# A change to a kernel

A Trainium2 kernel in raw Bass. Each change is traced through the code before it is run; then its result is given, and at the end why.

## The inputs

From the reference program:

~~~python
D_MODEL = 2048
BATCH = 1
SEQ = 256
DEPTH = 1
CHUNK = 64
MIX_WIDTH = D_MODEL
GLA_HEADS = 4
GLA_DV = MIX_WIDTH // 2 // GLA_HEADS
GLA_DK = GLA_DV // 2
GLA_GATE_RANK = 16
GLA_TAU = 16.0
RET_HEADS = 4
RET_DV = MIX_WIDTH // 2 // RET_HEADS
RET_DK = RET_DV
ROPE_BASE = 10000.0
PEER_HEADS = 8
PEER_NKEYS = 128
PEER_N = PEER_NKEYS * PEER_NKEYS
PEER_QDIM = 256
PEER_TOPK = 16
PEER_TOKEN_BLOCK = 128
LN_EPS = 1e-5
DEEPNORM_ALPHA = (2 * DEPTH) ** 0.25
DEEPNORM_BETA = (8 * DEPTH) ** -0.25
PROJ_SIZES = (GLA_HEADS * GLA_DK, GLA_HEADS * GLA_DK, GLA_HEADS * GLA_DV, GLA_HEADS * GLA_DV, GLA_GATE_RANK,
              RET_HEADS * RET_DK, RET_HEADS * RET_DK, RET_HEADS * RET_DV, RET_HEADS * RET_DV)
PROJ_COLS = sum(PROJ_SIZES)
VALUE_SLOTS = (2, 7)
kernel_name = "hybrid_gla_retention_peer_block"
_drawn_inputs = setup_inputs
def setup_inputs(seed: int = 0) -> dict:
    key = jax.random.key(seed)
    ks = jax.random.split(key, 16)
    f32 = jnp.float32
    def nrm(k, shape, scale):
        return jax.random.normal(k, shape, f32) * scale
    col_scale = jnp.concatenate([jnp.full((n,), DEEPNORM_BETA if i in VALUE_SLOTS else 1.0, f32)
                                 for i, n in enumerate(PROJ_SIZES)])
    return {
        "x": nrm(ks[0], (BATCH, SEQ, D_MODEL), 1.0),
        "w_in": nrm(ks[1], (DEPTH, D_MODEL, PROJ_COLS), D_MODEL ** -0.5) * col_scale,
        "w_gla_gate_up": nrm(ks[2], (DEPTH, GLA_GATE_RANK, GLA_HEADS * GLA_DK), GLA_GATE_RANK ** -0.5),
        "b_gla_gate": nrm(ks[3], (DEPTH, GLA_HEADS * GLA_DK), 0.1),
        "gla_norm_g": 1.0 + nrm(ks[4], (DEPTH, GLA_HEADS * GLA_DV), 0.02),
        "ret_norm_g": 1.0 + nrm(ks[5], (DEPTH, RET_HEADS * RET_DV), 0.02),
        "w_out": nrm(ks[6], (DEPTH, MIX_WIDTH, D_MODEL), MIX_WIDTH ** -0.5 * DEEPNORM_BETA),
        "ln1_g": 1.0 + nrm(ks[7], (DEPTH, D_MODEL), 0.02),
        "ln1_b": nrm(ks[8], (DEPTH, D_MODEL), 0.02),
        "w_peer_q": nrm(ks[9], (DEPTH, D_MODEL, PEER_HEADS * PEER_QDIM), D_MODEL ** -0.5),
        "peer_subkeys": nrm(ks[10], (DEPTH, PEER_HEADS, 2, PEER_NKEYS, PEER_QDIM // 2), (PEER_QDIM // 2) ** -0.5),
        "peer_u": nrm(ks[11], (DEPTH, PEER_N, D_MODEL), D_MODEL ** -0.5),
        "peer_v": nrm(ks[12], (DEPTH, PEER_N, D_MODEL), DEEPNORM_BETA),
        "ln2_g": 1.0 + nrm(ks[13], (DEPTH, D_MODEL), 0.02),
        "ln2_b": nrm(ks[14], (DEPTH, D_MODEL), 0.02),
    }
def setup_inputs(seed=0):
    import zlib
    import numpy as np
    out = dict(_drawn_inputs(seed))
    spreads = {}
    factors = {'gla_norm_g': 3.24, 'ret_norm_g': 3.302, 'ln2_g': 2.781, 'ln2_b': 2.788}
    for name, (base, spread) in spreads.items():
        noise = np.random.default_rng([zlib.crc32(name.encode()), seed]).standard_normal(out[name].shape)
        drawn = base * np.exp(spread * noise) if base else spread * noise
        out[name] = jnp.asarray(drawn.astype(out[name].dtype))
    for name, factor in factors.items():
        out[name] = (out[name] * factor).astype(out[name].dtype)
    return out
~~~

## The kernel

This version passes the check below. Parts that the changes do not touch are left out, as marked.

~~~python
import numpy as np
from contextlib import ExitStack
import concourse.bass as bass
from concourse import mybir
F32 = mybir.dt.float32
F32R = mybir.dt.float32r
U32 = mybir.dt.uint32
ALU = mybir.AluOpType
ACT = mybir.ActivationFunctionType
AX = mybir.AxisListType
P = 128
T, D = 256, 2048
TT, KT = T // P, D // P
CH = 64
NCH = T // CH
GH, GDK, GDV = 4, 128, 256
RH, RDK, RDV = 4, 256, 256
RANK = 16
PH, NK, TOPK = 8, 128, 16
COL = 512
EPS = 1e-5
ALPHA = 2 ** 0.25
LOW = -3.0e38
GQ, GV, GLR = 0, 1024, 3072
RQ, RV = GLR + RANK, GLR + RANK + 2048
A_END, B_END, O_END, Q_END = 6, 14, 18, 22
LEVELS = 6
SLOT = (0, 2, 1)
LOG_GAMMA = np.log(1.0 - 2.0 ** (-5.0 - np.arange(RH, dtype=np.float32))).astype(np.float32)
CHUNK_DECAY = np.exp(LOG_GAMMA * CH).astype(np.float32)
KEEP = {"ident": P, "iota": P, "iota16": TOPK}
MIX = {"cos": T, "sin": T, "scan": T, "masks": (LEVELS + 1) * P, "dintra": RH * P, "qdec": RH * T, "kdec": RH}
def constants():
    c = {}
    c["ident"] = np.eye(P, dtype=np.float32)
    c["iota"] = np.broadcast_to(np.arange(P, dtype=np.float32), (P, P))
    c["iota16"] = np.broadcast_to(np.arange(TOPK, dtype=np.float32), (P, TOPK))
    half = RDK // 2
    inv = np.float32(10000.0) ** (-np.arange(half, dtype=np.float32) / np.float32(half))
    ang = np.arange(T, dtype=np.float32)[None, :] * inv.astype(np.float32)[:, None]
    c["cos"], c["sin"] = np.cos(ang), np.sin(ang)
    t = np.arange(T)
    c["scan"] = np.broadcast_to((t % CH != 0).astype(np.float32), (P, T))
    m, n = np.meshgrid(np.arange(P), np.arange(P), indexing="ij")
    masks = [(m // (CH >> l) == n // (CH >> l)) & (m // (CH >> (l + 1)) != n // (CH >> (l + 1))) for l in range(LEVELS)]
    c["masks"] = np.concatenate([*masks, m == n], axis=1)
    same = m // CH == n // CH
    scale = np.float32(RDK ** -0.5)
    c["dintra"] = np.concatenate([np.where(same, np.exp(g * np.abs(m - n).astype(np.float32)), 0) * scale for g in LOG_GAMMA], axis=1)
    i = (t % CH).astype(np.float32)
    c["qdec"] = np.concatenate([np.broadcast_to(np.exp(g * (i + 1)), (P, T)) for g in LOG_GAMMA], axis=1)
    c["kdec"] = np.stack([np.exp(g * (CH - 1 - i[:P])) * scale for g in LOG_GAMMA], axis=1)
    pack = lambda names: np.ascontiguousarray(np.concatenate([c[k].astype(np.float32) for k in names], axis=1))
    return pack(KEEP), pack(MIX)
def build(nc, x, w_in, w_up, b_gate, gla_g, ret_g, w_out, ln1_g, ln1_b, w_q, subkeys, peer_u, peer_v,
          ln2_g, ln2_b, keep_c, mix_c, out):
    ctx = ExitStack()
    with ctx:
        sem = lambda name: ctx.enter_context(nc.semaphore(name))
        base = -(-nc.sbuf_base // 64) * 64
        K = 1024
        def at(name, off, shape, dt=F32):
            return nc.alloc_sbuf_tensor_at(name, shape, dt, offset=base + off)
        BIG, HT, WRK, CST = 0, 128 * K, 160 * K, 200 * K
        act_w = at("act_w", BIG, [P, P, T])
        xT_hi, xT_lo = at("xT_hi", HT, [P, KT, T], F32R), at("xT_lo", HT + 16 * K, [P, KT, T], F32R)
# ... lines 67 to 80 left out
        small = at("small", CST + 5 * K, [P, 256])
        keepc = at("keepc", CST, [P, sum(KEEP.values())])
        HL = BIG + 32 * K
# ... lines 84 to 100 left out
        scores = at("scores", BIG + 80 * K, [P, TT, 2 * PH, NK])
        scores2 = at("scores2", BIG, [P, TT, 2 * PH, NK])
        cand = at("cand", BIG + 16 * K, [P, TT * PH, TOPK * TOPK])
        cand2 = at("cand2", BIG + 32 * K, [P, TT * PH, TOPK * TOPK])
        pick = at("pick", BIG + 48 * K, [P, TT * PH * TOPK, TOPK])
        vals = at("vals", BIG + 112 * K, [P, TT, 2 * PH, TOPK])
        idx_u = at("idx_u", BIG + 114 * K, [P, TT, 2 * PH, TOPK], U32)
        idx_f = at("idx_f", BIG + 116 * K, [P, TT, PH, 2, TOPK])
        tops = at("tops", BIG + 118 * K, [P, TT * PH, TOPK])
        sel_u = at("sel_u", BIG + 119 * K, [P, TT * PH, TOPK], U32)
        sel_ab = at("sel_ab", BIG + 120 * K, [P, 2, TT * PH, TOPK], U32)
        sel_f = at("sel_f", BIG + 122 * K, [P, 2, TT * PH, TOPK])
        ijg = at("ijg", BIG + 124 * K, [P, 3, TT, P])
        ijgT = at("ijgT", CST + 2 * K, [P, 3, T])
        u_raw = at("u_raw", WRK, [P, 2, 4 * COL])
        u_t = at("u_t", WRK + 16 * K, [P, 2, 8 * P])
        u_hi = at("u_hi", WRK + 24 * K, [P, 2, 8 * P], F32R)
        u_lo = at("u_lo", WRK + 32 * K, [P, 2, 8 * P], F32R)
        hot_j = at("hot_j", WRK, [P, 2, 4, P])
        hot_i = at("hot_i", WRK + 4 * K, [P, 2, 4, P])
# ... lines 121 to 128 left out
        h1_dram = nc.dram_tensor("h1_dram", [T, D], F32, kind="Internal").ap()
        def cols(tensor, table, name):
            off = 0
            for k, n in table.items():
                if k == name:
                    return tensor[:, off:off + n]
                off += n
        ident = cols(keepc, KEEP, "ident")
        iota = cols(keepc, KEEP, "iota")
        iota16 = cols(keepc, KEEP, "iota16")
# ... lines 139 to 142 left out
        rstd = small[:, 136:152]
# ... lines 144 to 146 left out
        gmax = small[:, 200:216]
        wup_sb = wup[0:RANK, :]
        glrT = at("glrT", CST + 2 * K, [P, T])
        ps = ctx.enter_context(nc.psum_tensor("ps", [P, 8, 512], F32))
        def bank(i, n=1):
            return ps[:, i:i + n, :].rearrange("p a b -> p (a b)")
# ... lines 153 to 165 left out
        sk_in, sk_mm, sk_sb, score_mm, score_sb = (sem(n) for n in ("sk_in", "sk_mm", "sk_sb", "score_mm", "score_sb"))
        soft_d, soft_e, ijg_done, ijg_mm, ijg_sb = (sem(n) for n in ("soft_d", "soft_e", "ijg_done", "ijg_mm", "ijg_sb"))
        u_in = [sem("u_in0"), sem("u_in1")]
        uhalf_free, uhi_done, ulo_done, uparts_free, uacc_free = (
            sem(n) for n in ("uhalf_free", "uhi_done", "ulo_done", "uparts_free", "uacc_free"))
        hot_done, spread_mm, spread_free = sem("hot_done"), sem("spread_mm"), sem("spread_free")
# ... lines 172 to 178 left out
        u_rows = peer_u[0].rearrange("(i b l) (q d) -> i q l b d", b=4, l=32, q=4)
        v_rows = peer_v[0].rearrange("(i j) d -> i j d", j=P)
        def raw_count(g):
            return 16 * (g + 1) if not isinstance(g, int) or g < O_END else 16 * O_END + 64 * (g + 1 - O_END)
        block = ctx.enter_context(nc.Block())
        @block.sync
        def _(sp):
# ... lines 186 to 193 left out
            def load(g, w, col):
                for kq in range(4):
                    sp.wait_ge(raw_free, 4 * g + kq + 1)
                    sp.dma_start(raw[:, kq, :].rearrange("p (k n) -> p k n", k=4),
                                 w_rows(w, kq)[:, :, bass.ds(col, COL)]).then_inc(raw_in[kq], 16)
# ... lines 199 to 227 left out
            sp.sem_inc(uhalf_free, 4)
            sp.wait_ge(h1_out, 16)
            sp.wait_ge(tr_lo, 24)
            with sp.Fori(0, P // 2) as ii:
                for s in range(2):
                    sp.wait_ge(uhalf_free, ii * 4 + 2 * s + 2)
                    for q in range(4):
                        sp.dma_start(u_raw[32 * q:32 * q + 32, s, :].rearrange("p (b d) -> p b d", b=4),
                                     u_rows[bass.ds(ii * 2 + s, 1), q].rearrange("i l b d -> l (i b) d")).then_inc(u_in[s], 16)
            sp.sem_inc(vraw_free, 4)
            sp.wait_ge(uparts_free, 2 + 2 * P)
# ... lines 239 to 250 left out
        def act_transposed(act, use):
            for c in range(KT // 2):
                q = use * 8 + c
                act.wait_ge(tr_done, q + 1)
                act.activation(xT_hi[:, 2 * c:2 * c + 2, :].rearrange("p a b -> p (a b)"), bank(4 + c % 4), ACT.Copy).then_inc(tr_hi, 1)
        def silu_sb_of(s):
            return silu_sb[:, :, s * K:(s + 1) * K]
        @block.scalar
        def _(act):
# ... lines 260 to 264 left out
            def hi_step(g, kq):
                act.wait_ge(raw_in[kq], raw_count(g))
                act.wait_ge(parts_free, 4 * g + kq + 1)
                act.activation(w_hi[:, kq % 2, :], raw[:, kq, :], ACT.Copy).then_inc(hi_done, 1)
            def evac_n(g, par, dst, tile):
                act.wait_ge(parts_free, 2 + 4 * (g + 1))
                act.activation(dst[:, bass.ds(tile, 4), :], bank(2 * par, 2).rearrange("p (a b) -> p a b", a=4), ACT.Copy).then_inc(acc_free, 1)
            def evac_t(g, par, col):
                act.wait_ge(parts_free, 2 + 4 * (g + 1))
                act.activation(proj_t[:, :, bass.ds(col, COL)], ps[:, 2 * par:2 * par + 2, :], ACT.Copy).then_inc(acc_free, 1)
            def group_n(g, par, dst, g0, evac=True):
                for kq in range(4):
                    hi_step(g, kq)
                    if kq == 0 and evac:
                        evac_n(g - 1, 1 - par, dst, 4 * (g - 1 - g0))
            def group_t(g, par, evac=True):
                for kq in range(4):
                    hi_step(g, kq)
                    if kq == 0 and evac:
                        evac_t(g - 1, 1 - par, (g - 1 - A_END) * COL)
# ... lines 285 to 340 left out
            for a in range(TT):
                act.wait_ge(score_mm, a + 1)
                act.activation(scores[:, a].rearrange("p a b -> p (a b)"), bank(4 * a, 4), ACT.Copy).then_inc(score_sb, 1)
            act.wait_ge(soft_d, 1)
            act.activation(tops[:], tops[:], ACT.Exp).then_inc(soft_e, 1)
            act.wait_ge(ijg_mm, 1)
            act.activation(ijgT[:].rearrange("p a b -> p (a b)"), bank(0, 2)[:, 0:3 * T], ACT.Copy).then_inc(ijg_sb, 1)
            def gelu(i, par):
                act.wait_ge(uparts_free, 2 * i + 4)
                act.activation(act_w[:, bass.ds(i, 1), :].rearrange("p a t -> p (a t)"), bank(par)[:, 0:T], ACT.Gelu).then_inc(uacc_free, 1)
            def u_tile(i, par, evac=True):
                for f in range(2):
                    act.wait_ge(uhalf_free, 4 + 2 * i + f + 1)
                    act.wait_ge(uparts_free, 2 * i + f + 1)
                    act.activation(u_hi[:, f, :], u_t[:, f, :], ACT.Copy).then_inc(uhi_done, 1)
                    if f == 0 and evac:
                        gelu(i - 1, 1 - par)
            u_tile(0, 0, evac=False)
            u_tile(1, 1)
            with act.Fori(1, P // 2) as ii:
                for s in range(2):
                    u_tile(ii * 2 + s, s)
            gelu(P - 1, 1)
            act.wait_ge(spread_free, 2 + T // 4)
# ... lines 365 to 397 left out
        def _(dve):
# ... lines 399 to 402 left out
            def lo_step(g, kq):
                dve.wait_ge(hi_done, 4 * g + kq + 1)
                dve.tensor_tensor(w_lo[:, kq % 2, :], raw[:, kq, :], w_hi[:, kq % 2, :].bitcast(F32), ALU.subtract).then_inc(raw_free, 1)
# ... lines 406 to 559 left out
            for a in range(TT):
                dve.wait_ge(score_sb, a + 1)
                for r in range(2 * PH):
                    dve.max(vals[:, a, r, 0:8], scores[:, a, r, :])
            dve.drain()
            for a in range(TT):
                for r in range(2 * PH):
                    dve.max_index(idx_u[:, a, r, 0:8], vals[:, a, r, 0:8], scores[:, a, r, :])
                    dve.match_replace(scores2[:, a, r, :], vals[:, a, r, 0:8], scores[:, a, r, :], LOW)
            dve.drain()
            for a in range(TT):
                for r in range(2 * PH):
                    dve.max(vals[:, a, r, 8:16], scores2[:, a, r, :])
            dve.drain()
            for a in range(TT):
                for r in range(2 * PH):
                    dve.max_index(idx_u[:, a, r, 8:16], vals[:, a, r, 8:16], scores2[:, a, r, :])
            for a in range(TT):
                v = vals[:, a].rearrange("p (h s) k -> p h s k", s=2)
                for h in range(PH):
                    dve.tensor_tensor(cand[:, a * PH + h, :].rearrange("p (a b) -> p a b", a=TOPK),
                                      v[:, h, 0, :].unsqueeze(2).to_broadcast([P, TOPK, TOPK]),
                                      v[:, h, 1, :].unsqueeze(1).to_broadcast([P, TOPK, TOPK]), ALU.add)
            dve.drain()
            dve.tensor_copy(idx_f[:].rearrange("p a h s k -> p (a h s k)"), idx_u[:].rearrange("p a r k -> p (a r k)"))
            for n in range(TT * PH):
                dve.max(tops[:, n, 0:8], cand[:, n, :])
            dve.drain()
            for n in range(TT * PH):
                dve.max_index(sel_u[:, n, 0:8], tops[:, n, 0:8], cand[:, n, :])
                dve.match_replace(cand2[:, n, :], tops[:, n, 0:8], cand[:, n, :], LOW)
            dve.drain()
            for n in range(TT * PH):
                dve.max(tops[:, n, 8:16], cand2[:, n, :])
            dve.drain()
            for n in range(TT * PH):
                dve.max_index(sel_u[:, n, 8:16], tops[:, n, 8:16], cand2[:, n, :])
            dve.tensor_copy(gmax[:], tops[:, :, 0])
            dve.drain()
            dve.tensor_tensor(tops[:], tops[:], gmax[:].unsqueeze(2).to_broadcast([P, TT * PH, TOPK]), ALU.subtract).then_inc(soft_d, 1)
            dve.tensor_scalar(sel_ab[:, 0], sel_u[:], 4, None, ALU.logical_shift_right)
            dve.tensor_scalar(sel_ab[:, 1], sel_u[:], 15, None, ALU.bitwise_and)
            dve.drain()
            dve.tensor_copy(sel_f[:], sel_ab[:])
            dve.drain()
            for s in range(2):
                if s:
                    dve.drain()
                dve.tensor_tensor(pick[:], sel_f[:, s].rearrange("p n k -> p (n k)").unsqueeze(2).to_broadcast([P, TT * P, TOPK]),
                                  iota16.unsqueeze(1).to_broadcast([P, TT * P, TOPK]), ALU.is_equal)
                dve.drain()
                for n in range(TT * PH):
                    p4 = pick[:, n * TOPK:(n + 1) * TOPK, :]
                    dve.tensor_tensor(p4, p4, idx_f[:, n // PH, n % PH, s, :].unsqueeze(1).to_broadcast([P, TOPK, TOPK]), ALU.mult)
                dve.drain()
                dve.tensor_reduce(ijg[:, s].rearrange("p a k -> p (a k)"), pick[:], AX.X, ALU.add)
            dve.wait_ge(soft_e, 1)
            dve.tensor_reduce(gmax[:], tops[:], AX.X, ALU.add)
            dve.drain()
            dve.reciprocal(rstd[:], gmax[:])
            dve.drain()
            dve.tensor_tensor(ijg[:, 2].rearrange("p a (h k) -> p (a h) k", k=TOPK), tops[:],
                              rstd[:].unsqueeze(2).to_broadcast([P, TT * PH, TOPK]), ALU.mult).then_inc(ijg_done, 1)
            def u_transpose(ii, s, f):
                if f == 0:
                    dve.wait_ge(u_in[s], ii * 64 + 64)
                if not (isinstance(ii, int) and 2 * s + f < 2):
                    dve.wait_ge(ulo_done, ii * 4 + 2 * s + f - 1)
                src = u_raw[:, s, :].rearrange("p (b f l) -> p b f l", b=4, l=32)[:, :, 8 * f:8 * f + 8, :]
                dst = u_t[:, f, :].rearrange("p (f b l) -> p b f l", f=8, b=4)
                for b in range(4):
                    ins = dve.transpose(dst[:, b], src[:, b])
                ins.then_inc(uhalf_free, 1)
            def u_low(half, f):
                dve.wait_ge(uhi_done, half + 1)
                ins = dve.tensor_tensor(u_lo[:, f, :], u_t[:, f, :], u_hi[:, f, :].bitcast(F32), ALU.subtract)
                ins.then_inc(ulo_done, 1)
            def u_tile(ii, s, first=False):
                for f in range(2):
                    u_transpose(ii, s, f)
                    if not (first and f == 0):
                        u_low(ii * 4 + 2 * s + f - 1, 1 - f)
            u_tile(0, 0, first=True)
            u_tile(0, 1)
            with dve.Fori(1, P // 2) as ii:
                for s in range(2):
                    u_tile(ii, s)
            u_low(2 * P - 1, 1)
            dve.wait_ge(ijg_sb, 1)
            dve.wait_ge(uacc_free, 2 + P)
            grid = act_w[:].rearrange("p i t -> p t i")
            def hot(tg, r):
                dve.wait_ge(spread_mm, 2 * tg + r + 1)
                for k in range(4):
                    t = bass.ds(tg * 8 + (4 * r + k), 1)
                    dve.tensor_scalar(hot_j[:, r, k, :], iota, ijgT[:, 1, t], None, ALU.is_equal)
                    ins = dve.tensor_scalar(hot_i[:, r, k, :], iota, ijgT[:, 0, t], ijgT[:, 2, t], ALU.is_equal, ALU.mult)
                ins.then_inc(hot_done, 1)
            def spread(tg, r, q):
                dve.wait_ge(spread_mm, 2 + q + 1)
                g4 = grid[:, bass.ds(tg, 4), :]
                dve.tensor_tensor(g4, g4, bank(2 + r).rearrange("p (t i) -> p t i", t=4), ALU.mult).then_inc(spread_free, 1)
            dve.sem_inc(spread_mm, 2)
            hot(0, 0)
            hot(0, 1)
            spread(0, 0, 0)
            with dve.Fori(1, T // 8) as tg:
                hot(tg, 0)
                spread(tg * 8 - 4, 1, 2 * tg - 1)
                hot(tg, 1)
                spread(tg * 8, 0, 2 * tg)
            spread(T - 4, 1, T // 4 - 1)
# ... lines 672 to 684 left out
        def _(pool):
            pool.wait_ge(stat_done, 1)
            pool.tensor_tensor(rstd[:], var16[:], power[:], ALU.pow).then_inc(rstd_done, 1)
            for use in range(2):
                pool.wait_ge(ln_stat, use + 1)
                pool.tensor_tensor(rstd[:, 0:TT], var16[:, 0:TT], power[:, 0:TT], ALU.pow).then_inc(ln_rstd, 1)
        @block.tensor
        def _(pe):
            def transposed(src, use, tiles):
                for c in range(KT // 2):
                    q = use * 8 + c
                    if c >= 4:
                        pe.wait_ge(tr_lo, q - 3)
                    for k in range(2):
                        for a in range(TT):
                            o = (k * TT + a) * P
                            ins = pe.transpose(bank(4 + c % 4)[:, o:o + P], tiles(src, a, 2 * c + k), ident)
                    ins.then_inc(tr_done, 1)
            by_tile = lambda s, a, k: s[:, a, k * P:(k + 1) * P]
            def three(o, lh, ll, rh, rl, start, stop, lint=False):
                pe.matmul(o, lh, rh, start=start, stop=False, skip_group_check=lint)
                pe.matmul(o, lh, rl, start=False, stop=False, skip_group_check=lint)
                return pe.matmul(o, ll, rh, start=False, stop=stop, skip_group_check=lint)
# ... lines 708 to 778 left out
            def values(h, a, ret):
                return proj_t[:, a, 2 * K * ret + h * GDV:2 * K * ret + (h + 1) * GDV]
            def half(c):
                return slice(CH * (c % 2), CH * (c % 2) + CH)
# ... lines 783 to 851 left out
            pe.wait_ge(ijg_done, 1)
            pe.wait_ge(score_sb, 2)
            for s in range(3):
                for a in range(TT):
                    o = (s * TT + a) * P
                    ins = pe.transpose(bank(0, 2)[:, o:o + P], ijg[:, s, a, :], ident)
            ins.then_inc(ijg_mm, 1)
            pe.wait_ge(ijg_sb, 1)
            pe.sem_inc(uparts_free, 2)
            pe.sem_inc(uacc_free, 2)
            with pe.Fori(0, P // 2) as ii:
                for s in range(2):
                    pe.wait_ge(uacc_free, ii * 2 + s + 1)
                    for f in range(2):
                        pe.wait_ge(ulo_done, ii * 4 + 2 * s + f + 1)
                        for k in range(8):
                            c = slice(k * P, (k + 1) * P)
                            kt = 8 * f + k
                            ins = three(bank(s)[:, 0:T], u_hi[:, f, c], u_lo[:, f, c], xT_hi[:, kt, :], xT_lo[:, kt, :], kt == 0, kt == KT - 1)
                        ins.then_inc(uparts_free, 1)
            pe.sem_inc(spread_free, 2)
            with pe.Fori(0, T // 8) as tg:
                for r in range(2):
                    pe.wait_ge(hot_done, tg * 2 + r + 1)
                    pe.wait_ge(spread_free, tg * 2 + r + 1)
                    for k in range(4):
                        ins = pe.matmul(bank(2 + r)[:, k * P:(k + 1) * P], hot_j[:, r, k, :], hot_i[:, r, k, :], start=True, stop=True)
                    ins.then_inc(spread_mm, 1)
            pe.sem_inc(vparts_free, 2)
            pe.wait_ge(spread_free, 2 + T // 4)
            def v_tile(i, s, start=False, stop=False):
                pe.wait_ge(vraw_free, 4 + i + 1)
                for a in range(TT):
                    t = slice(a * P, (a + 1) * P)
                    mh, ml = m_hi[:, s % 2, t], m_lo[:, s % 2, t]
                    for p, (m, v) in enumerate(((mh, v_hi), (mh, v_lo), (ml, v_hi))):
                        for c in range(4):
                            ins = pe.matmul(bank(4 * a + c), m, v[:, s % 2, c * 512:(c + 1) * 512], start=start and p == 0, stop=stop and p == 2)
                ins.then_inc(vparts_free, 1)
# ... lines 891 to 897 left out
_INS = ["x", "w_in", "w_gla_gate_up", "b_gla_gate", "gla_norm_g", "ret_norm_g", "w_out", "ln1_g", "ln1_b",
        "w_peer_q", "peer_subkeys", "peer_u", "peer_v", "ln2_g", "ln2_b"]
def kernel(**inputs):
# ... lines 901 to 905 left out
    for name, a in [(n, inputs[n]) for n in _INS] + [("keep_c", keep_c), ("mix_c", mix_c)]:
        a = np.ascontiguousarray(a)
        arrays[f"in_{name}"] = a
        args.append(nc.dram_tensor(f"in_{name}", a.shape, mybir.dt.from_np(a.dtype), kind="ExternalInput").ap())
    args.append(nc.dram_tensor("out_0", (1, T, D), F32, kind="ExternalOutput").ap())
# ... lines 911 to 914 left out
~~~

## The check

Each version is built for the chip and then run in the instruction-level simulator with its race detector on. The run must end, and the outputs must be finite and agree with the reference within bounds. A version can fail by a data race, a semaphore race, a deadlock, NaN or inf, wrong values, a read of memory that it has not written, or a refusal by the build. The simulator fills memory that was never written with NaN and refuses most reads of bytes that still belong to an earlier tile.

## Change 1, to the kernel above

~~~diff
--- before.py
+++ after.py
@@ -23,18 +23,20 @@
 LOW = -3.0e38
 GQ, GV, GLR = 0, 1024, 3072
 RQ, RV = GLR + RANK, GLR + RANK + 2048
+U_ROUTE, U_ONES = 48, 64
 A_END, B_END, O_END, Q_END = 6, 14, 18, 22
 LEVELS = 6
 SLOT = (0, 2, 1)
 LOG_GAMMA = np.log(1.0 - 2.0 ** (-5.0 - np.arange(RH, dtype=np.float32))).astype(np.float32)
 CHUNK_DECAY = np.exp(LOG_GAMMA * CH).astype(np.float32)
-KEEP = {"ident": P, "iota": P, "iota16": TOPK}
+KEEP = {"ident": P, "iota": P, "iota16": TOPK, "one": 1}
 MIX = {"cos": T, "sin": T, "scan": T, "masks": (LEVELS + 1) * P, "dintra": RH * P, "qdec": RH * T, "kdec": RH}
 def constants():
     c = {}
     c["ident"] = np.eye(P, dtype=np.float32)
     c["iota"] = np.broadcast_to(np.arange(P, dtype=np.float32), (P, P))
     c["iota16"] = np.broadcast_to(np.arange(TOPK, dtype=np.float32), (P, TOPK))
+    c["one"] = np.ones((P, 1))
     half = RDK // 2
     inv = np.float32(10000.0) ** (-np.arange(half, dtype=np.float32) / np.float32(half))
     ang = np.arange(T, dtype=np.float32)[None, :] * inv.astype(np.float32)[:, None]
@@ -78,7 +80,7 @@
         glr_hi = at("glr_hi", BIG + 64 * K, [P, KT, P], F32R)
         glr_lo = at("glr_lo", BIG + 72 * K, [P, KT, P], F32R)
         wup = at("wup", WRK + 37 * K, [P, GH * GDK])
-        small = at("small", CST + 5 * K, [P, 256])
+        small = at("small", CST + 17 * K // 4, [P, 256])
         keepc = at("keepc", CST, [P, sum(KEEP.values())])
         HL = BIG + 32 * K
         b_cum, lvl_e, lvl_q, lvl_k, q_in, k_out, k_outT, a_gla = (
@@ -99,10 +101,10 @@
         sk_raw = at("sk_raw", BIG + 96 * K, [P, 2 * PH, P])
         skT = at("skT", BIG + 104 * K, [P, 2 * PH, P])
         scores = at("scores", BIG + 80 * K, [P, TT, 2 * PH, NK])
-        scores2 = at("scores2", BIG, [P, TT, 2 * PH, NK])
-        cand = at("cand", BIG + 16 * K, [P, TT * PH, TOPK * TOPK])
-        cand2 = at("cand2", BIG + 32 * K, [P, TT * PH, TOPK * TOPK])
-        pick = at("pick", BIG + 48 * K, [P, TT * PH * TOPK, TOPK])
+        scores2 = at("scores2", BIG + 64 * K, [P, TT, 2 * PH, NK])
+        cand = at("cand", BIG + 96 * K, [P, TT * PH, TOPK * TOPK])
+        cand2 = at("cand2", BIG + 80 * K, [P, TT * PH, TOPK * TOPK])
+        pick = at("pick", BIG + 64 * K, [P, TT * PH * TOPK, TOPK])
         vals = at("vals", BIG + 112 * K, [P, TT, 2 * PH, TOPK])
         idx_u = at("idx_u", BIG + 114 * K, [P, TT, 2 * PH, TOPK], U32)
         idx_f = at("idx_f", BIG + 116 * K, [P, TT, PH, 2, TOPK])
@@ -111,13 +113,14 @@
         sel_ab = at("sel_ab", BIG + 120 * K, [P, 2, TT * PH, TOPK], U32)
         sel_f = at("sel_f", BIG + 122 * K, [P, 2, TT * PH, TOPK])
         ijg = at("ijg", BIG + 124 * K, [P, 3, TT, P])
-        ijgT = at("ijgT", CST + 2 * K, [P, 3, T])
+        ijgT = at("ijgT", CST + 5 * K // 4, [P, 3, T])
         u_raw = at("u_raw", WRK, [P, 2, 4 * COL])
-        u_t = at("u_t", WRK + 16 * K, [P, 2, 8 * P])
-        u_hi = at("u_hi", WRK + 24 * K, [P, 2, 8 * P], F32R)
-        u_lo = at("u_lo", WRK + 32 * K, [P, 2, 8 * P], F32R)
-        hot_j = at("hot_j", WRK, [P, 2, 4, P])
-        hot_i = at("hot_i", WRK + 4 * K, [P, 2, 4, P])
+        u_t = at("u_t", WRK + 16 * K, [P, 4, 4 * P])
+        u_lo = at("u_lo", WRK + 16 * K, [P, 4, 4 * P], F32R)
+        u_hi = at("u_hi", WRK + 24 * K, [P, 4, 4 * P], F32R)
+        gelu_sb = at("gelu_sb", CST + 21 * K // 4, [P, 2, T])
+        hot_j = at("hot_j", WRK + 32 * K, [P, 2, 4, P])
+        hot_i = at("hot_i", WRK + 36 * K, [P, 2, 4, P])
         v_raw = at("v_raw", HT, [P, 4, D])
         v_hi = at("v_hi", HT + 32 * K, [P, 2, D], F32R)
         v_lo = at("v_lo", HT + 48 * K, [P, 2, D], F32R)
@@ -135,6 +138,7 @@
                 off += n
         ident = cols(keepc, KEEP, "ident")
         iota = cols(keepc, KEEP, "iota")
+        one = cols(keepc, KEEP, "one")
         iota16 = cols(keepc, KEEP, "iota16")
         mc = lambda name: cols(mixc, MIX, name)
         bias4 = small[:, 0:4]
@@ -146,7 +150,7 @@
         last_e = small[:, 184:200]
         gmax = small[:, 200:216]
         wup_sb = wup[0:RANK, :]
-        glrT = at("glrT", CST + 2 * K, [P, T])
+        glrT = at("glrT", CST + 5 * K // 4, [P, T])
         ps = ctx.enter_context(nc.psum_tensor("ps", [P, 8, 512], F32))
         def bank(i, n=1):
             return ps[:, i:i + n, :].rearrange("p a b -> p (a b)")
@@ -166,8 +170,8 @@
         sk_in, sk_mm, sk_sb, score_mm, score_sb = (sem(n) for n in ("sk_in", "sk_mm", "sk_sb", "score_mm", "score_sb"))
         soft_d, soft_e, ijg_done, ijg_mm, ijg_sb = (sem(n) for n in ("soft_d", "soft_e", "ijg_done", "ijg_mm", "ijg_sb"))
         u_in = [sem("u_in0"), sem("u_in1")]
-        uhalf_free, uhi_done, ulo_done, uparts_free, uacc_free = (
-            sem(n) for n in ("uhalf_free", "uhi_done", "ulo_done", "uparts_free", "uacc_free"))
+        ut_done, uhi_done, ulo_done, uparts_free, uacc_free, gelu_done, gelu_free = (
+            sem(n) for n in ("ut_done", "uhi_done", "ulo_done", "uparts_free", "uacc_free", "gelu_done", "gelu_free"))
         hot_done, spread_mm, spread_free = sem("hot_done"), sem("spread_mm"), sem("spread_free")
         v_in = [sem(f"v_in{i}") for i in range(4)]
         v_hi_done, vraw_free, vparts_free = sem("v_hi_done"), sem("vraw_free"), sem("vparts_free")
@@ -225,17 +229,20 @@
                     sp.wait_ge(h1_done, 2)
                     sp.dma_start(sk_raw[:], subkeys[0].rearrange("h s k d -> k (h s) d")).then_inc(sk_in, 16)
                     sp.dma_start(h1_dram.rearrange("(a p) d -> p a d", p=P), y_sb[:]).then_inc(h1_out, 16)
-            sp.sem_inc(uhalf_free, 4)
             sp.wait_ge(h1_out, 16)
             sp.wait_ge(tr_lo, 24)
-            with sp.Fori(0, P // 2) as ii:
+            def load_u(ii, s):
+                for q in range(4):
+                    sp.dma_start(u_raw[32 * q:32 * q + 32, s, :].rearrange("p (b d) -> p b d", b=4),
+                                 u_rows[bass.ds(ii * 2 + s, 1), q].rearrange("i l b d -> l (i b) d")).then_inc(u_in[s], 16)
+            load_u(0, 0)
+            load_u(0, 1)
+            with sp.Fori(1, P // 2) as ii:
                 for s in range(2):
-                    sp.wait_ge(uhalf_free, ii * 4 + 2 * s + 2)
-                    for q in range(4):
-                        sp.dma_start(u_raw[32 * q:32 * q + 32, s, :].rearrange("p (b d) -> p b d", b=4),
-                                     u_rows[bass.ds(ii * 2 + s, 1), q].rearrange("i l b d -> l (i b) d")).then_inc(u_in[s], 16)
+                    sp.wait_ge(ut_done, ii * 8 + 4 * s - 4)
+                    load_u(ii, s)
             sp.sem_inc(vraw_free, 4)
-            sp.wait_ge(uparts_free, 2 + 2 * P)
+            sp.wait_ge(uparts_free, 4 + 4 * P)
             with sp.Fori(0, P // 4) as ii:
                 for s in range(4):
                     sp.wait_ge(vraw_free, ii * 4 + s + 1)
@@ -341,27 +348,42 @@
             for a in range(TT):
                 act.wait_ge(score_mm, a + 1)
                 act.activation(scores[:, a].rearrange("p a b -> p (a b)"), bank(4 * a, 4), ACT.Copy).then_inc(score_sb, 1)
+            def gelu(i, par, far):
+                act.wait_ge(uparts_free, 4 * i + 8)
+                if far:
+                    act.wait_ge(gelu_free, i - U_ONES + 1)
+                    act.activation(gelu_sb[:, par, :], bank(par)[:, 0:T], ACT.Gelu).then_inc(gelu_done, 1)
+                else:
+                    act.activation(act_w[:, bass.ds(i, 1), :].rearrange("p a t -> p (a t)"), bank(par)[:, 0:T], ACT.Gelu).then_inc(gelu_done, 1)
+            def u_tile(i, par, evac=True, far=False):
+                for f in range(4):
+                    act.wait_ge(ut_done, 4 * i + f + 1)
+                    act.activation(u_hi[:, f, :], u_t[:, f, :], ACT.Copy).then_inc(uhi_done, 1)
+                if evac:
+                    gelu(i - 1, 1 - par, far)
+            u_tile(0, 0, evac=False)
+            u_tile(1, 1)
+            with act.Fori(1, (U_ROUTE - 12) // 2) as ii:
+                for s in range(2):
+                    u_tile(ii * 2 + s, s)
             act.wait_ge(soft_d, 1)
             act.activation(tops[:], tops[:], ACT.Exp).then_inc(soft_e, 1)
-            act.wait_ge(ijg_mm, 1)
-            act.activation(ijgT[:].rearrange("p a b -> p (a b)"), bank(0, 2)[:, 0:3 * T], ACT.Copy).then_inc(ijg_sb, 1)
-            def gelu(i, par):
-                act.wait_ge(uparts_free, 2 * i + 4)
-                act.activation(act_w[:, bass.ds(i, 1), :].rearrange("p a t -> p (a t)"), bank(par)[:, 0:T], ACT.Gelu).then_inc(uacc_free, 1)
-            def u_tile(i, par, evac=True):
-                for f in range(2):
-                    act.wait_ge(uhalf_free, 4 + 2 * i + f + 1)
-                    act.wait_ge(uparts_free, 2 * i + f + 1)
-                    act.activation(u_hi[:, f, :], u_t[:, f, :], ACT.Copy).then_inc(uhi_done, 1)
-                    if f == 0 and evac:
-                        gelu(i - 1, 1 - par)
-            u_tile(0, 0, evac=False)
-            u_tile(1, 1)
-            with act.Fori(1, P // 2) as ii:
+            with act.Fori((U_ROUTE - 12) // 2, U_ROUTE // 2) as ii:
                 for s in range(2):
                     u_tile(ii * 2 + s, s)
-            gelu(P - 1, 1)
-            act.wait_ge(spread_free, 2 + T // 4)
+            act.wait_ge(ijg_mm, 1)
+            act.activation(ijgT[:].rearrange("p a b -> p (a b)"), bank(4, 2)[:, 0:3 * T], ACT.Copy).then_inc(ijg_sb, 1)
+            with act.Fori(U_ROUTE // 2, U_ONES // 2) as ii:
+                for s in range(2):
+                    u_tile(ii * 2 + s, s)
+            act.sem_inc(gelu_free, 2)
+            u_tile(U_ONES, 0)
+            u_tile(U_ONES + 1, 1, far=True)
+            with act.Fori(U_ONES // 2 + 1, P // 2) as ii:
+                for s in range(2):
+                    u_tile(ii * 2 + s, s, far=True)
+            gelu(P - 1, 1, True)
+            act.wait_ge(gelu_free, 2 + P - U_ONES)
             with act.Fori(0, P // 4) as ii:
                 for s in range(4):
                     i = ii * 4 + s
@@ -557,118 +579,137 @@
             with dve.Fori(O_END, Q_END) as g:
                 for kq in range(4):
                     lo_step(g, kq)
-            for a in range(TT):
-                dve.wait_ge(score_sb, a + 1)
-                for r in range(2 * PH):
-                    dve.max(vals[:, a, r, 0:8], scores[:, a, r, :])
-            dve.drain()
-            for a in range(TT):
-                for r in range(2 * PH):
-                    dve.max_index(idx_u[:, a, r, 0:8], vals[:, a, r, 0:8], scores[:, a, r, :])
-                    dve.match_replace(scores2[:, a, r, :], vals[:, a, r, 0:8], scores[:, a, r, :], LOW)
-            dve.drain()
-            for a in range(TT):
-                for r in range(2 * PH):
-                    dve.max(vals[:, a, r, 8:16], scores2[:, a, r, :])
-            dve.drain()
-            for a in range(TT):
-                for r in range(2 * PH):
-                    dve.max_index(idx_u[:, a, r, 8:16], vals[:, a, r, 8:16], scores2[:, a, r, :])
-            for a in range(TT):
-                v = vals[:, a].rearrange("p (h s) k -> p h s k", s=2)
-                for h in range(PH):
-                    dve.tensor_tensor(cand[:, a * PH + h, :].rearrange("p (a b) -> p a b", a=TOPK),
-                                      v[:, h, 0, :].unsqueeze(2).to_broadcast([P, TOPK, TOPK]),
-                                      v[:, h, 1, :].unsqueeze(1).to_broadcast([P, TOPK, TOPK]), ALU.add)
-            dve.drain()
-            dve.tensor_copy(idx_f[:].rearrange("p a h s k -> p (a h s k)"), idx_u[:].rearrange("p a r k -> p (a r k)"))
-            for n in range(TT * PH):
-                dve.max(tops[:, n, 0:8], cand[:, n, :])
-            dve.drain()
-            for n in range(TT * PH):
-                dve.max_index(sel_u[:, n, 0:8], tops[:, n, 0:8], cand[:, n, :])
-                dve.match_replace(cand2[:, n, :], tops[:, n, 0:8], cand[:, n, :], LOW)
-            dve.drain()
-            for n in range(TT * PH):
-                dve.max(tops[:, n, 8:16], cand2[:, n, :])
-            dve.drain()
-            for n in range(TT * PH):
-                dve.max_index(sel_u[:, n, 8:16], tops[:, n, 8:16], cand2[:, n, :])
-            dve.tensor_copy(gmax[:], tops[:, :, 0])
-            dve.drain()
-            dve.tensor_tensor(tops[:], tops[:], gmax[:].unsqueeze(2).to_broadcast([P, TT * PH, TOPK]), ALU.subtract).then_inc(soft_d, 1)
-            dve.tensor_scalar(sel_ab[:, 0], sel_u[:], 4, None, ALU.logical_shift_right)
-            dve.tensor_scalar(sel_ab[:, 1], sel_u[:], 15, None, ALU.bitwise_and)
-            dve.drain()
-            dve.tensor_copy(sel_f[:], sel_ab[:])
-            dve.drain()
-            for s in range(2):
-                if s:
-                    dve.drain()
-                dve.tensor_tensor(pick[:], sel_f[:, s].rearrange("p n k -> p (n k)").unsqueeze(2).to_broadcast([P, TT * P, TOPK]),
-                                  iota16.unsqueeze(1).to_broadcast([P, TT * P, TOPK]), ALU.is_equal)
-                dve.drain()
-                for n in range(TT * PH):
-                    p4 = pick[:, n * TOPK:(n + 1) * TOPK, :]
-                    dve.tensor_tensor(p4, p4, idx_f[:, n // PH, n % PH, s, :].unsqueeze(1).to_broadcast([P, TOPK, TOPK]), ALU.mult)
-                dve.drain()
-                dve.tensor_reduce(ijg[:, s].rearrange("p a k -> p (a k)"), pick[:], AX.X, ALU.add)
-            dve.wait_ge(soft_e, 1)
-            dve.tensor_reduce(gmax[:], tops[:], AX.X, ALU.add)
-            dve.drain()
-            dve.reciprocal(rstd[:], gmax[:])
-            dve.drain()
-            dve.tensor_tensor(ijg[:, 2].rearrange("p a (h k) -> p (a h) k", k=TOPK), tops[:],
-                              rstd[:].unsqueeze(2).to_broadcast([P, TT * PH, TOPK]), ALU.mult).then_inc(ijg_done, 1)
-            def u_transpose(ii, s, f):
+            def u_quarter(ii, s, f):
                 if f == 0:
                     dve.wait_ge(u_in[s], ii * 64 + 64)
-                if not (isinstance(ii, int) and 2 * s + f < 2):
-                    dve.wait_ge(ulo_done, ii * 4 + 2 * s + f - 1)
-                src = u_raw[:, s, :].rearrange("p (b f l) -> p b f l", b=4, l=32)[:, :, 8 * f:8 * f + 8, :]
-                dst = u_t[:, f, :].rearrange("p (f b l) -> p b f l", f=8, b=4)
-                for b in range(4):
-                    ins = dve.transpose(dst[:, b], src[:, b])
-                ins.then_inc(uhalf_free, 1)
-            def u_low(half, f):
-                dve.wait_ge(uhi_done, half + 1)
-                ins = dve.tensor_tensor(u_lo[:, f, :], u_t[:, f, :], u_hi[:, f, :].bitcast(F32), ALU.subtract)
-                ins.then_inc(ulo_done, 1)
-            def u_tile(ii, s, first=False):
-                for f in range(2):
-                    u_transpose(ii, s, f)
-                    if not (first and f == 0):
-                        u_low(ii * 4 + 2 * s + f - 1, 1 - f)
-            u_tile(0, 0, first=True)
-            u_tile(0, 1)
-            with dve.Fori(1, P // 2) as ii:
+                dve.wait_ge(uparts_free, ii * 8 + 4 * s + f + 1)
+                dve.transpose(u_t[:, f, :].rearrange("p (f b l) -> p b f l", f=4, b=4),
+                              u_raw[:, s, :].rearrange("p (b f l) -> p b f l", b=4, l=32)[:, :, 4 * f:4 * f + 4, :]).then_inc(ut_done, 1)
+            def route_best(stage, part):
+                a, rows = part // 2, range(8 * (part % 2), 8 * (part % 2) + 8)
+                sums = range(4 * part, 4 * part + 4)
+                dve.drain()
+                if stage == 0:
+                    if part % 2 == 0:
+                        dve.wait_ge(score_sb, a + 1)
+                    for r in rows:
+                        dve.max(vals[:, a, r, 0:8], scores[:, a, r, :])
+                elif stage == 1:
+                    for r in rows:
+                        dve.max_index(idx_u[:, a, r, 0:8], vals[:, a, r, 0:8], scores[:, a, r, :])
+                        dve.match_replace(scores2[:, a, r, :], vals[:, a, r, 0:8], scores[:, a, r, :], LOW)
+                elif stage == 2:
+                    for r in rows:
+                        dve.max(vals[:, a, r, 8:16], scores2[:, a, r, :])
+                elif stage == 3:
+                    v = vals[:, a].rearrange("p (h s) k -> p h s k", s=2)
+                    for r in rows:
+                        dve.max_index(idx_u[:, a, r, 8:16], vals[:, a, r, 8:16], scores2[:, a, r, :])
+                    for n in sums:
+                        h = n % PH
+                        dve.tensor_tensor(cand[:, n, :].rearrange("p (a b) -> p a b", a=TOPK),
+                                          v[:, h, 0, :].unsqueeze(2).to_broadcast([P, TOPK, TOPK]),
+                                          v[:, h, 1, :].unsqueeze(1).to_broadcast([P, TOPK, TOPK]), ALU.add)
+                elif stage == 4:
+                    for n in sums:
+                        dve.max(tops[:, n, 0:8], cand[:, n, :])
+                elif stage == 5:
+                    for n in sums:
+                        dve.max_index(sel_u[:, n, 0:8], tops[:, n, 0:8], cand[:, n, :])
+                        dve.match_replace(cand2[:, n, :], tops[:, n, 0:8], cand[:, n, :], LOW)
+                elif stage == 6:
+                    for n in sums:
+                        dve.max(tops[:, n, 8:16], cand2[:, n, :])
+                else:
+                    for n in sums:
+                        dve.max_index(sel_u[:, n, 8:16], tops[:, n, 8:16], cand2[:, n, :])
+            def route_split():
+                dve.drain()
+                dve.tensor_copy(gmax[:], tops[:, :, 0])
+                dve.tensor_copy(idx_f[:].rearrange("p a h s k -> p (a h s k)"), idx_u[:].rearrange("p a r k -> p (a r k)"))
+                dve.tensor_scalar(sel_ab[:, 0], sel_u[:], 4, None, ALU.logical_shift_right)
+                dve.tensor_scalar(sel_ab[:, 1], sel_u[:], 15, None, ALU.bitwise_and)
+                dve.drain()
+                dve.tensor_tensor(tops[:], tops[:], gmax[:].unsqueeze(2).to_broadcast([P, TT * PH, TOPK]), ALU.subtract).then_inc(soft_d, 1)
+                dve.tensor_copy(sel_f[:], sel_ab[:])
+            def route_pick(s, a, stage):
+                rows = slice(a * P, (a + 1) * P)
+                dve.drain()
+                if stage == 0:
+                    dve.tensor_tensor(pick[:, rows], sel_f[:, s, a * PH:(a + 1) * PH].rearrange("p n k -> p (n k)").unsqueeze(2).to_broadcast([P, P, TOPK]),
+                                      iota16.unsqueeze(1).to_broadcast([P, P, TOPK]), ALU.is_equal)
+                elif stage == 1:
+                    p4 = pick[:, rows].rearrange("p (h k) a -> p h k a", h=PH)
+                    dve.tensor_tensor(p4, p4, idx_f[:, a, :, s, :].unsqueeze(2).to_broadcast([P, PH, TOPK, TOPK]), ALU.mult)
+                else:
+                    dve.tensor_reduce(ijg[:, s, a], pick[:, rows], AX.X, ALU.add)
+            def route_gates():
+                dve.wait_ge(soft_e, 1)
+                dve.drain()
+                dve.tensor_reduce(gmax[:], tops[:], AX.X, ALU.add)
+                dve.drain()
+                dve.reciprocal(rstd[:], gmax[:])
+                dve.drain()
+                dve.tensor_tensor(ijg[:, 2].rearrange("p a (h k) -> p (a h) k", k=TOPK), tops[:],
+                                  rstd[:].unsqueeze(2).to_broadcast([P, TT * PH, TOPK]), ALU.mult).then_inc(ijg_done, 1)
+            for i in range(U_ROUTE):
+                for f in range(4):
+                    u_quarter(i // 2, i % 2, f)
+                if i < 32:
+                    route_best(i // 4, i % 4)
+                elif i == 32:
+                    route_split()
+                elif i < 45:
+                    route_pick((i - 33) // 6, (i - 33) // 3 % 2, (i - 33) % 3)
+                elif i == 45:
+                    route_gates()
+            dve.wait_ge(ijg_sb, 1)
+            with dve.Fori(U_ROUTE // 2, U_ONES // 2) as ii:
                 for s in range(2):
-                    u_tile(ii, s)
-            u_low(2 * P - 1, 1)
-            dve.wait_ge(ijg_sb, 1)
-            dve.wait_ge(uacc_free, 2 + P)
+                    for f in range(4):
+                        u_quarter(ii, s, f)
+                    dve.tensor_copy(act_w[:, bass.ds(U_ONES + (ii * 2 + s - U_ROUTE) * 4, 4), :], one.unsqueeze(2).to_broadcast([P, 4, T]))
             grid = act_w[:].rearrange("p i t -> p t i")
-            def hot(tg, r):
-                dve.wait_ge(spread_mm, 2 * tg + r + 1)
-                for k in range(4):
-                    t = bass.ds(tg * 8 + (4 * r + k), 1)
+            def hot(q, r, ks):
+                for k in ks:
+                    if k == 0:
+                        dve.wait_ge(spread_mm, q + 1)
+                    t = bass.ds(q * 4 + k, 1)
                     dve.tensor_scalar(hot_j[:, r, k, :], iota, ijgT[:, 1, t], None, ALU.is_equal)
                     ins = dve.tensor_scalar(hot_i[:, r, k, :], iota, ijgT[:, 0, t], ijgT[:, 2, t], ALU.is_equal, ALU.mult)
-                ins.then_inc(hot_done, 1)
-            def spread(tg, r, q):
+                if ks[-1] == 3:
+                    ins.then_inc(hot_done, 1)
+            def spread(q, r):
                 dve.wait_ge(spread_mm, 2 + q + 1)
-                g4 = grid[:, bass.ds(tg, 4), :]
+                dve.drain()
+                g4 = grid[:, bass.ds(q * 4, 4), :]
                 dve.tensor_tensor(g4, g4, bank(2 + r).rearrange("p (t i) -> p t i", t=4), ALU.mult).then_inc(spread_free, 1)
+            def weigh(i, s):
+                dve.wait_ge(gelu_done, i + 1)
+                dve.drain()
+                row = act_w[:, bass.ds(i, 1), :].rearrange("p a t -> p (a t)")
+                dve.tensor_tensor(row, row, gelu_sb[:, s, :], ALU.mult).then_inc(gelu_free, 1)
+            def u_spread_tile(ii, s, first=False):
+                q = ii * 2 + s - U_ONES
+                u_quarter(ii, s, 0)
+                hot(q, s, (0, 1))
+                u_quarter(ii, s, 1)
+                hot(q, s, (2, 3))
+                u_quarter(ii, s, 2)
+                if not (first and s == 0):
+                    spread(q - 1, 1 - s)
+                u_quarter(ii, s, 3)
+                if not first:
+                    weigh(ii * 2 + s - 2, s)
             dve.sem_inc(spread_mm, 2)
-            hot(0, 0)
-            hot(0, 1)
-            spread(0, 0, 0)
-            with dve.Fori(1, T // 8) as tg:
-                hot(tg, 0)
-                spread(tg * 8 - 4, 1, 2 * tg - 1)
-                hot(tg, 1)
-                spread(tg * 8, 0, 2 * tg)
-            spread(T - 4, 1, T // 4 - 1)
+            for s in range(2):
+                u_spread_tile(U_ONES // 2, s, first=True)
+            with dve.Fori(U_ONES // 2 + 1, P // 2) as ii:
+                for s in range(2):
+                    u_spread_tile(ii, s)
+            spread(P - U_ONES - 1, 1)
+            weigh(P - 2, 0)
+            weigh(P - 1, 1)
             with dve.Fori(0, P // 4) as ii:
                 for s in range(4):
                     i = ii * 4 + s
@@ -685,9 +726,15 @@
         def _(pool):
             pool.wait_ge(stat_done, 1)
             pool.tensor_tensor(rstd[:], var16[:], power[:], ALU.pow).then_inc(rstd_done, 1)
-            for use in range(2):
+            def ln_power(use):
                 pool.wait_ge(ln_stat, use + 1)
                 pool.tensor_tensor(rstd[:, 0:TT], var16[:, 0:TT], power[:, 0:TT], ALU.pow).then_inc(ln_rstd, 1)
+            ln_power(0)
+            with pool.Fori(0, P) as i:
+                for f in range(4):
+                    pool.wait_ge(uhi_done, i * 4 + f + 1)
+                    pool.tensor_tensor(u_lo[:, f, :], u_t[:, f, :], u_hi[:, f, :].bitcast(F32), ALU.subtract).then_inc(ulo_done, 1)
+            ln_power(1)
         @block.tensor
         def _(pe):
             def transposed(src, use, tiles):
@@ -849,36 +896,46 @@
                 for r in range(2 * PH):
                     ins = pe.matmul(bank(4 * a, 4)[:, r * NK:(r + 1) * NK], qT[:, r, a * P:(a + 1) * P], skT[:, r, :], start=True, stop=True)
                 ins.then_inc(score_mm, 1)
+            pe.wait_ge(score_sb, 2)
+            pe.sem_inc(uparts_free, 4)
+            def u_tile(ii, s, first=False, spreads=False):
+                i = ii * 2 + s
+                if not first:
+                    pe.wait_ge(gelu_done, i - 1)
+                for f in range(4):
+                    pe.wait_ge(ulo_done, ii * 8 + 4 * s + f + 1)
+                    for k in range(4):
+                        c = slice(k * P, (k + 1) * P)
+                        kt = 4 * f + k
+                        ins = three(bank(s)[:, 0:T], u_hi[:, f, c], u_lo[:, f, c], xT_hi[:, kt, :], xT_lo[:, kt, :], kt == 0, kt == KT - 1)
+                    ins.then_inc(uparts_free, 1)
+                if spreads:
+                    q = i - U_ONES
+                    pe.wait_ge(hot_done, q + 1)
+                    pe.wait_ge(spread_free, q + 1)
+                    for k in range(4):
+                        ins = pe.matmul(bank(2 + s)[:, k * P:(k + 1) * P], hot_j[:, s, k, :], hot_i[:, s, k, :], start=True, stop=True)
+                    ins.then_inc(spread_mm, 1)
+            for s in range(2):
+                u_tile(0, s, first=True)
+            with pe.Fori(1, U_ROUTE // 2) as ii:
+                for s in range(2):
+                    u_tile(ii, s)
             pe.wait_ge(ijg_done, 1)
-            pe.wait_ge(score_sb, 2)
             for s in range(3):
                 for a in range(TT):
                     o = (s * TT + a) * P
-                    ins = pe.transpose(bank(0, 2)[:, o:o + P], ijg[:, s, a, :], ident)
+                    ins = pe.transpose(bank(4, 2)[:, o:o + P], ijg[:, s, a, :], ident)
             ins.then_inc(ijg_mm, 1)
-            pe.wait_ge(ijg_sb, 1)
-            pe.sem_inc(uparts_free, 2)
-            pe.sem_inc(uacc_free, 2)
-            with pe.Fori(0, P // 2) as ii:
+            with pe.Fori(U_ROUTE // 2, U_ONES // 2) as ii:
                 for s in range(2):
-                    pe.wait_ge(uacc_free, ii * 2 + s + 1)
-                    for f in range(2):
-                        pe.wait_ge(ulo_done, ii * 4 + 2 * s + f + 1)
-                        for k in range(8):
-                            c = slice(k * P, (k + 1) * P)
-                            kt = 8 * f + k
-                            ins = three(bank(s)[:, 0:T], u_hi[:, f, c], u_lo[:, f, c], xT_hi[:, kt, :], xT_lo[:, kt, :], kt == 0, kt == KT - 1)
-                        ins.then_inc(uparts_free, 1)
+                    u_tile(ii, s)
             pe.sem_inc(spread_free, 2)
-            with pe.Fori(0, T // 8) as tg:
-                for r in range(2):
-                    pe.wait_ge(hot_done, tg * 2 + r + 1)
-                    pe.wait_ge(spread_free, tg * 2 + r + 1)
-                    for k in range(4):
-                        ins = pe.matmul(bank(2 + r)[:, k * P:(k + 1) * P], hot_j[:, r, k, :], hot_i[:, r, k, :], start=True, stop=True)
-                    ins.then_inc(spread_mm, 1)
+            with pe.Fori(U_ONES // 2, P // 2) as ii:
+                for s in range(2):
+                    u_tile(ii, s, spreads=True)
             pe.sem_inc(vparts_free, 2)
-            pe.wait_ge(spread_free, 2 + T // 4)
+            pe.wait_ge(gelu_free, 2 + P - U_ONES)
             def v_tile(i, s, start=False, stop=False):
                 pe.wait_ge(vraw_free, 4 + i + 1)
                 for a in range(TT):
~~~

### Trace

1. The diff, hunk by hunk.
   - Constants: `U_ROUTE, U_ONES = 48, 64`, and a column of ones `"one"` in KEEP.
   - `small`, `ijgT` and `glrT` move. `gelu_sb` is new. `scores2`, `cand`, `cand2` and `pick` move to BIG+64K and up. `u_t`, `u_lo` and `u_hi` become four quarters, with `u_lo` on the bytes of `u_t`. `hot_j` and `hot_i` move to WRK+32K.
   - Semaphores: `ut_done`, `gelu_done` and `gelu_free` are new; `uhalf_free` is gone.
   - SP: the first two u loads are unguarded, the later ones wait on `ut_done`.
   - ACT: u tiles interleave with Exp and the `ijgT` copy; gelu goes to `act_w` or `gelu_sb`.
   - DVE: quarter transposes interleave with routing, then ones, then hot/spread/weigh.
   - Pool: takes over the low part.
   - PE: u tiles start after `score_sb`; `ijg` transposes use banks 4 and 5; spread matmuls run inside tiles 64..127.

2. Constants area, in bytes past CST. `keepc` has 273 floats = 1092, below 1280. `ijgT` spans 1280..4352, `small` 4352..5376, `gelu_sb` 5376..7424. The top is 204800 + 7424 = 212224 past `base`. The Trainium skill (SBUF) gives about 208 KiB usable, 212992, which leaves 768 bytes for `base` if the scratch is not counted in it. `nc.sbuf_base` is not printed, so a little build risk stays. `glrT` at 1280..2304 misses `keepc` and `small`. `pack` and `cols` walk the same dict, so `one` is column 272, filled by the host.

3. WRK area. `u_raw` 0..16K, `u_t`/`u_lo` 16..24K, `u_hi` 24..32K, `hot_j` 32..36K, `hot_i` 36..40K, ending exactly at CST. No overlap except the intended one.

4. Is the in-place `u_lo` safe? DVE waits `uparts_free >= 8ii+4s+f+1`. Tile 0: 1..4, met by PE's `sem_inc(uparts_free, 4)`. Tile 1, f=0: 5, met when PE ends quarter (0,0). Tile 127, f=3: 512, which is 4+4*126+4, quarter (126,3). ACT copies after `ut_done >= 4i+f+1`; Pool subtracts after `uhi_done` of the same count, so ACT's read of `u_t` precedes Pool's overwrite; PE waits `ulo_done`. Each quarter goes round a complete chain, and it closes for `u_hi` as well. Pool touches SBUF only, and each core reads its own partitions.

5. SP reuse of `u_raw`: ii=1, s=0 waits 4 (tile 0 transposed), s=1 waits 8; ii=63, s=1 waits 504 = tile 125 done. Each slot receives 64 per load and DVE waits `64ii+64`, the full count of all four DMAs. The final `uparts_free` wait is 516 = 4+512, which PE reaches.

6. The transpose operands are [P,4,4,32], with three free dimensions; the old ones had two. The skill's general layout has four dimensions. It does not state a limit for this instruction. A small build risk remains.

7. Routing buffers. `scores` 80..96K is dead after stage 1, before `cand2` in stage 5. `scores2` 64..80K is dead after stage 3, before `pick`. `cand` 96..112K covers `sk_raw`/`skT`, whose PE readers precede `score_mm` and `score_sb`. Stages 0..7 fill tiles 0..31, each part starting with a drain. `route_split` drains between `gmax` and its use. `route_pick` covers i=33..44 as (s,a,stage) = (0,0,0)..(1,1,2). Routing lies above 64K and near gelu rows 0..63 lie below, so the two do not touch.

8. Does the interleave deadlock? ACT waits `soft_d` after tile 35; DVE gives it at i=32. DVE waits `soft_e` at i=45, and ACT gives it before tile 36. PE waits `ijg_done` after tile 47; DVE gives it at i=45. DVE waits `ijg_sb` after the quarters of tile 47; ACT finishes tile 47, waits `ijg_mm`, copies banks 4 and 5. No cycle. Those banks were emptied by `score_sb` 2.

9. Ones: ii=24..31 write rows 64..127, after `ijg_sb`, so `ijg` at 124K is no longer needed. Row 64+4*(63-48)=124 is the last start. In range.

10. PSUM reuse of banks 0 and 1: tile i waits `gelu_done >= i-1`, which is gelu(i-2), the last user of that bank. Correct. ACT waits `uparts_free >= 4i+8` = end of tile i. Correct.

11. Far part counts. `gelu_free` starts at 2; gelu(64) waits 1, gelu(66) waits 3 = weigh(64), gelu(127) waits 64 = weigh(125). Final 66 = 2+64. `hot` for q waits `spread_mm >= q+1`, so group q-2 was read. `spread` q waits q+3, its own matmul. The algebra holds: far rows are 1 × weight × gelu.

12. Who orders near gelu rows against the first spread? `spread(0, 0)` runs in `u_spread_tile(32, 1, first=True)` and both reads and writes `grid[:, bass.ds(q * 4, 4), :]`, tokens 0..3 of all 128 rows, row 63 included. Row 63 is written by ACT: `u_tile(U_ONES, 0)` makes four `u_hi` copies of tile 64 and then `gelu(63, 1, False)`, raising `gelu_done` to 64. Does DVE wait for 64? `if not first: weigh(...)` leaves out the only DVE wait on `gelu_done` for tiles 64 and 65.

13. Indirect edges. DVE's waits up to `spread(0,0)` are `u_in`, `uparts_free` up to 4*65+2+1 = 263 (PE quarter (64,2)), and `spread_mm >= 3` (PE group 0). PE up to group 0 has waited `gelu_done >= 63` in tile 64, which covers gelu(62) and not gelu(63), and `ulo_done` up to 260. That comes from Pool on `uhi_done` 260, the ACT copy (64,3), which stands in the ACT queue before gelu(63). `hot_done` comes from DVE itself. `gelu_done >= 64` is asked only by PE in tile 65, after group 0. The old code had `dve.wait_ge(uacc_free, 2 + P)` before any spread; that wait was removed.

14. Thus, after copy (64,3), ACT's write of row 63 and DVE's read-modify-write of its tokens 0..3 have no edge between them. By duration, PE's last quarter probably lets gelu(63) finish first, so values would likely be right, but nothing orders them. Rows 0..62 are covered by 63. Far rows are not written by ACT at all.

15. Remaining places. The end of the spreads: the last weighs follow all spreads with drains, and ACT and PE wait `gelu_free` 66 before the v phase, so `hot_j` and `act_w` are settled. `ln_power(1)` after Pool's loop belongs to the second norm; layer_norm is left out. `sem_inc` on `spread_mm`, `spread_free` and `gelu_free` each precede dependent increments through waits.

16. Weighing. The race on `act_w` row 63 between `gelu(63)` on ACT and `spread(0, 0)` on DVE exists on every schedule as a missing edge, and a race detector should report it. The space total and the transpose's dimensions are minor build doubts. The forecast is a data race.

Verdict before the run: it fails with a data race (chance of passing: 10 in 100).

### Result

The version failed with a data race.

~~~text
RaceCondition: Single-core race (core 0)
READ(act_w_49) without proper synchronization with prior op WRITE(act_w_49) which is Activation instruction #497, but this READ is only synchronized with Activation instructions through #496.
Prior Instruction I-1218 : ACT Activation wait:S[uparts_free]>=260 out=[dt.float32@act_w_49_set+16128:[[32768, 128], [1, 256]]] in=[dt.float32@ps_set+512:[[4096, 128], [1, 256]], 0, 1, 0] func=ActivationFunctionType.Gelu  update:S[gelu_done]++1
Current Instruction I-2636 : DVE TensorTensor out=[dt.float32@act_w_49_set:[[32768, 128], [1, 4], [256, 128]]] in=[dt.float32@act_w_49_set:[[32768, 128], [1, 4], [256, 128]], dt.float32@ps_set+1024:[[4096, 128], [1, 512]]] op=AluOpType.mult  update:S[spread_free]++1
~~~

## Trying a fix

Steps 12 to 14 found this fault. The prior op is `gelu(63, 1, False)`: 260 = 4*63+8, offset 16128 = 63*256, PSUM offset 512 is bank 1. The current op is `spread(0, 0)` on bank 2. A repair can supply `gelu_done >= 64`, after the tile 64 transposes that ACT needs.

~~~diff
--- before.py
+++ after.py
@@ -698,4 +698,6 @@
                 u_quarter(ii, s, 2)
                 if not (first and s == 0):
+                    if first:
+                        dve.wait_ge(gelu_done, U_ONES)
                     spread(q - 1, 1 - s)
                 u_quarter(ii, s, 3)
~~~

The new wait counts gelus 0 to 63, so every near row is written before the first spread; later spreads follow on DVE. ACT reaches gelu 63 with the transposes of tile 64 and PE's tile 63, both independent of this wait, so no cycle arises. Later increments come from ACT in order after the counted ones. No space changes. The remaining risk is a fault in the far part or the left-out v phase that this race hid. Chance of passing: 87 in 100.

The patched version passed the check.

The run confirms that the patched version builds, simulates free of reported races and agrees with the reference; it was not run on a chip. The patch cures the fault. The wait stands once, in tile 65 after quarter 2, and gives up only the overlap of `gelu(63, 1, False)` with DVE's work from `spread(0, 0)` on. No second race showed. `uacc_free` is still created, though no printed line uses it any more, which is harmless.

## Why change 1 failed

Rule, from the message and the Trainium skill's overview page: engines run in parallel and are ordered only by semaphores, so a read-modify-write must be ordered, by a wait of its own or by a chain of waits, after every write that another engine makes earlier to the bytes it touches. Before the change, `dve.wait_ge(uacc_free, 2 + P)` stood ahead of all the spreads and counted every Gelu. On a chip a late Gelu could leave wrong values for tokens 0 to 3 of row 63; this was not run.

The trace in hindsight. Steps 12 and 13 decided it, and they hold. The failing run was built and simulated, which settles two build doubts: the 212224-byte top of step 2, and the three free dimensions of the transpose in step 6. The patched version's pass bears out the forecast that its wait closes no cycle. Step 14's view that the Gelu would probably finish first is a guess about time, which no run tested. The trace named no second fault, and the patched version showed none.

To carry over. When a phase that waited for a whole loop is interleaved with that loop, list every row its first access touches, and follow the waits to the last writer of each row, since a producer that runs one tile late may be missed by exactly one count.
